# A change to a kernel

A Trainium2 kernel in raw Bass. Each change is traced through the code before it is run; then its result is given, and at the end why.

## The inputs

From the reference program:

~~~python
D_MODEL = 1024
BATCH = 1
SEQ = 256
DEPTH = 2
DEC_BATCH = 8
DEC_SEQ = 8
PAST_LEN = 2048
PAGE_SIZE = 128
N_MIXERS = 2
N_LAYERS_A = (DEPTH + 1) // 2
N_LAYERS_B = DEPTH // 2
A_HEADS = 8
A_KEY = 128
A_VAL = D_MODEL // A_HEADS
B_HEADS = 4
B_KEY = D_MODEL // 2 // B_HEADS
B_VAL = D_MODEL // B_HEADS
B_GATE_RANK = 16
B_GATE_NORMALIZER = 16.0
CHUNK = 16
MEM_LEN = 256
X_HEADS = 4
X_HEAD_DIM = D_MODEL // X_HEADS
N_EXPERTS = 16
N_GROUPS = 4
EXPERTS_PER_GROUP = N_EXPERTS // N_GROUPS
TOP_K = 2
D_EXPERT = 512
DN_ALPHA = (2 * DEPTH) ** 0.25
DN_BETA = (8 * DEPTH) ** -0.25
LN_EPS = 1e-5
RMS_EPS = 1e-6
A_IN = 2 * A_HEADS * A_KEY + A_HEADS * A_VAL + D_MODEL
B_IN = 2 * B_HEADS * B_KEY + B_HEADS * B_VAL + D_MODEL + B_GATE_RANK
kernel_name = "hgrn2_gla_memxattn_grouped_moe_step"
F32 = jnp.float32
_drawn_inputs = setup_inputs
def setup_inputs(seed: int = 0) -> dict:
    key = jax.random.key(seed)
    ks = iter(jax.random.split(key, 32))
    def nrm(shape, scale):
        return jax.random.normal(next(ks), shape, F32) * scale
    D = D_MODEL
    return {
        "x_prompt": nrm((BATCH, SEQ, D), 1.0),
        "x_sample": nrm((DEC_BATCH, DEC_SEQ, D), 1.0),
        "state_hgrn": nrm((N_LAYERS_A, DEC_BATCH, A_HEADS, A_KEY, A_VAL), 0.5),
        "state_gla": nrm((N_LAYERS_B, DEC_BATCH, B_HEADS, B_KEY, B_VAL), 1.0),
        "cache_mem_k": nrm((DEPTH, DEC_BATCH, MEM_LEN, X_HEADS, X_HEAD_DIM), 1.0),
        "cache_mem_v": nrm((DEPTH, DEC_BATCH, MEM_LEN, X_HEADS, X_HEAD_DIM), 1.0),
        "mem_prompt": nrm((BATCH, MEM_LEN, D), 1.0),
        "hgrn_w_in": nrm((N_LAYERS_A, D, A_IN), D ** -0.5),
        "hgrn_lb_logits": nrm((DEPTH + 1, A_HEADS * A_KEY), 0.1),
        "hgrn_norm_g": 1.0 + nrm((N_LAYERS_A, A_VAL), 0.02),
        "hgrn_w_out": nrm((N_LAYERS_A, A_HEADS * A_VAL, D), DN_BETA * (A_HEADS * A_VAL) ** -0.5),
        "gla_w_in": nrm((N_LAYERS_B, D, B_IN), D ** -0.5),
        "gla_w_gk2": nrm((N_LAYERS_B, B_GATE_RANK, B_HEADS * B_KEY), B_GATE_RANK ** -0.5),
        "gla_b_gk2": nrm((N_LAYERS_B, B_HEADS * B_KEY), 0.02),
        "gla_norm_g": 1.0 + nrm((N_LAYERS_B, B_VAL), 0.02),
        "gla_w_out": nrm((N_LAYERS_B, B_HEADS * B_VAL, D), DN_BETA * (B_HEADS * B_VAL) ** -0.5),
        "xattn_w_q": nrm((DEPTH, D, D), D ** -0.5),
        "xattn_w_kv": nrm((DEPTH, D, 2 * D), D ** -0.5),
        "xattn_w_o": nrm((DEPTH, D, D), DN_BETA * D ** -0.5),
        "router_w": nrm((D, N_EXPERTS), D ** -0.5),
        "router_bias": nrm((N_EXPERTS,), 0.01),
        "moe_w_gate": nrm((DEPTH, N_EXPERTS, D, D_EXPERT), D ** -0.5),
        "moe_w_up": nrm((DEPTH, N_EXPERTS, D, D_EXPERT), D ** -0.5),
        "moe_w_down": nrm((DEPTH, N_EXPERTS, D_EXPERT, D), DN_BETA * D_EXPERT ** -0.5),
        "ln_g": 1.0 + nrm((DEPTH, 3, D), 0.02),
        "ln_b": nrm((DEPTH, 3, D), 0.02),
    }
def setup_inputs(seed=0):
    import zlib
    import numpy as np
    out = dict(_drawn_inputs(seed))
    spreads = {}
    factors = {'hgrn_norm_g': 3.232, 'gla_b_gk2': 6.455, 'gla_norm_g': 8.0}
    for name, (base, spread) in spreads.items():
        noise = np.random.default_rng([zlib.crc32(name.encode()), seed]).standard_normal(out[name].shape)
        drawn = base * np.exp(spread * noise) if base else spread * noise
        out[name] = __import__('jax').numpy.asarray(drawn.astype(out[name].dtype))
    for name, factor in factors.items():
        out[name] = (out[name] * factor).astype(out[name].dtype)
    return out
~~~

## The kernel

This version passes the check below. Parts that the changes do not touch are left out, as marked.

~~~python
from contextlib import ExitStack
import concourse.bass as bass
from concourse import mybir
F32 = mybir.dt.float32
F32R = mybir.dt.float32r
I32 = mybir.dt.int32
U32 = mybir.dt.uint32
ACT = mybir.ActivationFunctionType
ALU = mybir.AluOpType
AX_X = mybir.AxisListType.X
P = 128
D = 1024
KT = D // P
LAYERS = 2
PROMPT = 256
SAMPLES, SAMPLE_T = 8, 8
NT = PROMPT + SAMPLES * SAMPLE_T
# ... lines 18 to 24 left out
ALPHA = (2 * LAYERS) ** 0.25
# ... lines 26 to 28 left out
NR, NH = 4, 3
NB = 512
GCH = 24
KV_BLOCKS = (6, 2)
IN_BLOCKS = (8, 6)
BLOCKS0 = KV_BLOCKS[0] + IN_BLOCKS[0] + 6
BLOCKS1 = BLOCKS0 + KV_BLOCKS[1] + IN_BLOCKS[1] + 6
MOE_ORDER = []
for _e in range(EPG):
    MOE_ORDER += [("gate", _e, 0), ("gate", _e, 1), ("up", _e, 0), ("up", _e, 1)]
    if _e:
        MOE_ORDER += [("down", _e - 1, 0), ("down", _e - 1, 1)]
MOE_ORDER += [("down", EPG - 1, 0), ("down", EPG - 1, 1)]
# ... lines 42 to 49 stand in the diff
    return KV_BLOCKS[0] if l == 0 else BLOCKS0 + KV_BLOCKS[1]
def kv_outs(l):
    return 16 * (KV_BLOCKS[0] + l * KV_BLOCKS[1]) // 2
def block_kind(l, n):
# ... lines 54 to 60 left out
CHUNKS0 = 2 * BLOCKS0 + KV_CHUNKS
CHUNKS1 = 2 * BLOCKS1 + 2 * KV_CHUNKS
def chunk_no(db):
    k = 2 * db
    for l in range(LAYERS):
        if db >= first_block(l) + IN_BLOCKS[l] + 4:
            k += KV_CHUNKS
    return k
def keys_no(l):
    return chunk_no(first_block(l) + IN_BLOCKS[l] + 3) + 2
def in_end(l):
    return chunk_no(first_block(l) + IN_BLOCKS[l])
# ... lines 73 to 78 left out
def split_limit(db):
    l = 0 if db < BLOCKS0 else 1
    if db < first_block(l) + IN_BLOCKS[l]:
# ... lines 82 to 84 left out
def slot_of(k):
    return (k - CHUNKS0) % NR if k < CHUNKS0 else (k - CHUNKS1) % NR
# ... lines 87 to 92 left out
def moe_loads_of(l, j):
    r = j % MR
    return (dense_loads(r, CHUNKS0 if l == 0 else CHUNKS1) if r < NR else 0) + j // MR + 1
# ... lines 96 to 98 left out
def side_start(i):
    return 4 if isinstance(i, int) and i == 0 else i * SIDES + 5
# ... lines 101 to 104 left out
def side_order(first, last):
    out = [(1 if first else -1, "cw", 0)]
    for j, (what, n) in sorted(SIDE.items()):
        if (what == "own" and not first) or (what in ("ix", "t") and last):
# ... lines 109 to 111 left out
def x_rows(db):
    n = KT // len(X_AFTER)
    return range(X_AFTER.index(db) * n, X_AFTER.index(db) * n + n) if db in X_AFTER else ()
# ... lines 115 to 130 left out
def decoder_step(nc, a):
    with ExitStack() as ctx:
# ... lines 133 to 136 left out
        with nc.sbuf_tensor("raw", [P, NR, 4, NB], F32) as raw:
            pass
        w_lo = sb("w_lo", [P, NR, 4, NB], F32R)
# ... lines 140 to 150 left out
        before = sb("before", [P, P])
# ... lines 152 to 185 left out
        ps = ctx.enter_context(nc.psum_tensor("ps", [P, 8, 512], F32))
# ... lines 187 to 194 left out
        for l in range(LAYERS):
            H, V, VB, _ = mixer_shape(l)
            own = {"q": ([P, H, NT], F32), "k": ([P, H, NT], F32), "b": ([P, H, NT], F32), "e": ([P, 4, H, NT], F32),
# ... lines 198 to 226 left out
        st_moe = stage("moe", {
# ... lines 228 to 254 left out
        x_go = sem("x_go")
# ... lines 256 to 311 left out
        def block_source(db):
            if db < KV_BLOCKS[0]:
                return a["xattn_w_kv"][db // 4], (db % 4) * NB
            l = 0 if db < BLOCKS0 else 1
            if db < first_block(l):
                return a["xattn_w_kv"][1], (4 + db - first_block(1)) * NB
            n = db - first_block(l)
# ... lines 319 to 327 left out
        def _(sp):
            def load(k, groups, src, dst=None):
                l = 0 if k < CHUNKS0 else 1
                n = k - NR - keys_no(l)
                if k >= CHUNKS0 and k - CHUNKS0 < NR:
# ... lines 333 to 335 left out
                elif k >= NR:
                    sp.wait_ge(w_used, at(k - NR + 1, groups, GCH))
# ... lines 338 to 346 left out
            def dense(first, last, groups):
                for k in range(first, last):
                    l = 0 if k < CHUNKS0 else 1
                    n = k - keys_no(l)
                    if 0 <= n < KV_CHUNKS:
                        kind, n = ("k", n) if n < BATCHES else ("v", n - BATCHES + NH)
                        load(k, groups, memory(l, kind, n), raw[:, slot_of(k)].rearrange("p (t u) c -> p t u c", u=2))
                        if (kind, n) == ("k", 3):
                            values(l, 0)
                        elif (kind, n) == ("k", BATCHES - 1):
                            values(l, 1)
                            values(l, 2)
                        elif (kind, n) == ("v", 4):
                            sp.wait_ge(at_sc, 4 * l + 3)
                            values(l, 5)
                    else:
                        k2 = k - l * KV_CHUNKS - (KV_CHUNKS if n >= KV_CHUNKS else 0)
                        w, col = block_source(k2 // 2)
                        load(k, groups, chunk_of(w, col, k2 % 2))
                        if n == KV_CHUNKS + 1:
                            sp.wait_ge(at_sc, 4 * l + 4)
                            for n in range(6, BATCHES):
                                values(l, n)
            def group(l, base, groups, g, first):
                order = [4, 5, 6, 7, 0, 1, 2, 3] + list(range(MR, GCH)) if first else range(GCH)
                for j in order:
# ... lines 373 to 375 left out
                    if isinstance(g, int):
# ... lines 377 to 380 left out
                    if first and NR <= j < MR:
                        sp.wait_ge(at_ol, 4 * (l + 1))
                    elif first and j < NR:
                        sp.wait_ge(w_used, at(base - NR + j + 1, groups, GCH))
# ... lines 385 to 398 left out
            dense(3, 2 * KV_BLOCKS[0], None)
# ... lines 400 to 402 left out
            done = 2 * KV_BLOCKS[0]
            for l in range(LAYERS):
                H, V, VB, _ = mixer_shape(l)
# ... lines 406 to 414 left out
                        sp.wait_ge(hd_qp, 2)
                    sp.dma_start(m["states"][h % 3], s_in[:, h].rearrange("b k v -> k b v")).then_inc(s0_in[h % 3], 16)
                if l == 1:
                    for part in range(2):
# ... lines 419 to 429 stand in the diff
                state_in(1)
                dense(in_end(l), in_end(l) + NR, groups)
                state_in(2)
                done = in_end(l) + NR
# ... lines 434 to 442 left out
                dense(done, last, groups)
                done = last
                group(l, last, 0 if groups is None else groups, 0, True)
                sp.wait_ge(rt_n, l + 1)
                nl = sp.value_load(n_last[0:1, 0:1], min_val=3, max_val=11)
                with sp.Fori(1, nl) as i:
                    group(l, last, i if groups is None else groups + i, i % GROUPS, False)
                group(l, last, nl if groups is None else groups + nl, GROUPS - 1, False)
                groups = nl + 1 if groups is None else groups + nl + 1
            sp.wait_ge(mo[1]["out"], nl * 16 + 16)
# ... lines 453 to 460 left out
        def _(pool):
# ... lines 462 to 471 left out
            nc.gpsimd.sem_inc(ident_made, 1)
# ... lines 473 to 517 left out
            nc.gpsimd.sem_inc(consts, 1)
            def kv_store(db):
                par = db % 2
                l, c = divmod(db if db < KV_BLOCKS[0] else 4 + 4 + db - first_block(1), 4)
                pool.wait_ge(evac[par], db // 2 + 1)
                dst = a["mem_k_prompt" if c < 2 else "mem_v_prompt"][l, 0].rearrange("(t p) h d -> p t (h d)", p=P)
                pool.dma_start(dst[:, :, (c % 2) * NB:(c % 2 + 1) * NB], kv_staged(db)).then_inc(kv_out[par], 16)
            for db in range(KV_BLOCKS[0]):
                kv_store(db)
            def load_ln(q):
                if q == 3:
                    pool.wait_ge(mo[0]["z"], nl * 3 + 5)
                    nc.gpsimd.sem_inc(x_go, 1)
# ... lines 531 to 534 left out
            def tables(l):
# ... lines 536 to 557 left out
                nc.gpsimd.sem_inc(hd_tab, 1)
# ... lines 559 to 597 left out
            def head_mask(l, h):
                n = 8 * l + h
                pool.wait_ge(hd_kl, n + 1)
                if h:
                    pool.wait_ge(hd_us, us_done(l, h))
                    pool.wait_ge(hd_carry, min(n + 2, 8 * l + mixer_shape(l)[0]))
                nc.gpsimd.tensor_tensor(masked_keys(l)[0:96], high_low_keys(l)[0:96].bitcast(F32).unsqueeze(2).to_broadcast([96, 2, 4, P]),
# ... lines 605 to 613 stand in the diff
                head_levels(l, 0)
                head_levels(l, 1)
                for nb in range(IN_BLOCKS[l]):
                    if block_kind(l, nb)[0] == "v":
                        db = first_block(l) + nb
# ... lines 619 to 636 left out
                    pool.dma_start(x_rows_out[l][1 + t * P:1 + t * P + live(t), :], x[0:live(t), t, :]).then_inc(ln_in, 16)
                pool.dma_start(x_rows_out[l][0:1, :], x[P - 1:P, 2, :]).then_inc(ln_in, 16)
                pool.wait_ge(ln_in, rows_kept(l))
                load_ln(3 * l + 2)
# ... lines 641 to 661 stand in the diff
        def _(act):
            splits = [0]
            def split(k, groups):
                r = slot_of(k)
# ... lines 666 to 675 left out
                nc.scalar.activation(hi_at(hi_slot(k)), raw_at(r), ACT.Copy).then_inc(w_high, 1)
            def split_expert(l, j, g, first):
                base = CHUNKS0 if l == 0 else CHUNKS1
                act.wait_ge(loaded[j % MR], at(16 * moe_loads_of(l, j), g, 16 * GCH // MR))
                act.wait_ge(w_used, at(base if first and j < MH else base + j - MH + 1, g, GCH))
                nc.scalar.activation(hi_at(j % MH), raw_at(j % MR), ACT.Copy).then_inc(w_high, 1)
            def split_next(n, g):
# ... lines 683 to 685 left out
                nc.scalar.activation(hi_at(hi_slot(k)), raw_at(slot_of(k)), ACT.Copy).then_inc(w_high, 1)
# ... lines 687 to 694 left out
            def transposed(u, hi, tiles, kts):
                for kt in kts:
                    act.wait_ge(xt_ps, 8 * u + kt + 1)
                    nc.scalar.activation(hi[:, kt, 0:tiles * P], ps[:, turn_bank(u, kt), 0:tiles * P], ACT.Copy).then_inc(xt_h, 1)
            def tile_rstd(q, t):
# ... lines 700 to 703 left out
                nc.scalar.activation(rs, rs, ACT.Exp, scale=-0.5).then_inc(ln_rstd, 1)
            def turned(u, t):
                n = live(t)
                per = NB // n
                for half in range(KT // per):
                    act.wait_ge(xt_ps, turns(u, t) + half + 1)
                    nc.scalar.activation(xt_hi[:, per * half:per * (half + 1), t * P:t * P + n],
                                         ps[:, turn_bank0(u, t) + half, :].rearrange("p (k s) -> p k s", s=n), ACT.Copy).then_inc(xt_h, 1)
            def layer_norm(q, u, moe=False):
                def rows_hi(t):
                    act.wait_ge(ln_done, norms(q) + t + 1)
                    nc.scalar.activation(st_moe["xn_hi"][:, t, :], x[:, t, :], ACT.Copy).then_inc(mo[q // 3]["xh"], 1)
# ... lines 716 to 728 left out
            def gate_exps(l, c):
# ... lines 730 to 734 left out
                nc.scalar.activation(e[:, 1, hs, :], e[:, 0, hs, :], ACT.Exp, scale=-gs)
                nc.scalar.activation(e[:, 3, hs, :], e[:, 3, hs, :], ACT.Exp, scale=gs)
                nc.scalar.activation(e[:, 2, hs, :], b, ACT.Exp, scale=gs)
                nc.scalar.activation(e[:, 0, hs, :], e[:, 0, hs, :], ACT.Exp, scale=gs)
                nc.scalar.activation(m["dc"][:, hs, 0:NCH], b[:, :, CH - 1:PROMPT:CH], ACT.Exp, scale=gs)
                nc.scalar.activation(m["dc"][:, hs, NCH:NCH + 8], b[:, :, PROMPT + 7:NT:8], ACT.Exp, scale=gs).then_inc(hd_e, 1)
            def head_keys(l, h):
                m, n = st_mix[l], l * 8 + h
                act.wait_ge(hd_tr, n + 1)
                nc.scalar.activation(m["kt"][:, n % 2], ps[:, 2, 0:PROMPT], ACT.Copy).then_inc(hd_kt, 1)
                if h:
                    act.wait_ge(hd_km, n)
                nc.scalar.activation(high_low_keys(l)[0:96], ps[0:96, 2, PROMPT:2 * PROMPT].rearrange("p (f k) -> p f k", f=2), ACT.Copy).then_inc(hd_kh, 1)
            def head_rows(l, h):
                V, m, n = mixer_shape(l)[1], st_mix[l], l * 8 + h
                act.wait_ge(hd_in, n + 1)
                nc.scalar.activation(m["os"][:, 0], ps[:, 5, 0:2 * V], ACT.Copy).then_inc(hd_os, 1)
            def head_mid(l, h):
# ... lines 753 to 756 left out
                nc.scalar.activation(m["st"][:, n % 2, 0:V], ps[:, 3, 0:V], ACT.Copy).then_inc(hd_mid, 1)
# ... lines 758 to 765 left out
            def head_norm(l, h):
# ... lines 767 to 771 left out
                nc.scalar.activation(m["rn"][:], ps[:, 4, 0:NT], ACT.Ln, bias=eps[:, 0:1], scale=1.0 / V).then_inc(hd_ln, 1)
                act.wait_ge(hd_ln, n + 1)
                nc.scalar.activation(m["rn"][:], m["rn"][:], ACT.Exp, scale=-0.5).then_inc(hd_r, 1)
                act.wait_ge(hd_y, n + 1)
                nc.scalar.activation(xt_hi[:, h * VB:(h + 1) * VB, 0:NT], m["y"][:], ACT.Copy).then_inc(hd_hi, 1)
            nc.scalar.preload_act_table_set("natural_log_exp_and_others")
            def memory_rows(t, half):
                act.wait_ge(xt_ps, 4 * t + 2 * half + 2)
                nc.scalar.activation(st_kv["mem_hi"][:, 4 * half:4 * half + 4, t * P:(t + 1) * P], ps[:, 4 + 2 * t + half, :].rearrange("p (k s) -> p k s", s=P),
                                     ACT.Copy).then_inc(xt_h, 2)
            def first_piece(kc):
                act.wait_ge(first_in[kc] if kc < 3 else loaded[slot_of(0)], 16)
                nc.scalar.activation(hi_at(hi_slot(0))[:, kc, :], raw_at(slot_of(0))[:, kc, :], ACT.Copy).then_inc(first_high if kc < 3 else w_high, 1)
# ... lines 785 to 793 left out
            for db in range(KV_BLOCKS[0]):
# ... lines 795 to 797 left out
                block_out(db, None, kv_staged(db), ps[:, 4 * par:4 * par + 2, :], ACT.Copy).then_inc(evac[par], 1)
# ... lines 799 to 801 left out
            nc.scalar.activation(r_hi[:], router[:], ACT.Copy).then_inc(rt_w, 1)
# ... lines 803 to 805 left out
            for l in range(LAYERS):
# ... lines 807 to 812 left out
                def decay_args():
                    act.wait_ge(mx_lr, 1)
                    nc.scalar.activation(m["lr_t"], ps[0:16, 7, 0:NT], ACT.Copy).then_inc(mx_lrc, 1)
# ... lines 816 to 818 left out
                def decay_logs():
                    act.wait_ge(mx_lrc, 5)
                    nc.scalar.activation(m["b"][:], m["b"][:], ACT.Exp, scale=-1.0).then_inc(mx_lrc, 1)
                    act.wait_ge(mx_lrc, 6)
                    nc.scalar.activation(m["b"][:], m["b"][:], ACT.Ln, bias=1.0).then_inc(mx_ln, 1)
                for nb in range(IN_BLOCKS[l]):
# ... lines 825 to 834 left out
                    elif kind == "v":
# ... lines 836 to 842 left out
                        nc.scalar.activation(m["v"][64:P, 2, c * NB:(c + 1) * NB], ps[0:64, 4 * par + 2, :], ACT.Copy).then_inc(v_high, 1)
# ... lines 844 to 851 left out
                    else:
                        if kind == "q":
                            gate_exps(1, 0)
                        block_out(db, groups, m[kind][:], four, ACT.Copy,
                                  scale=float(P) ** -0.5 if kind == "q" else 1.0).then_inc(evac[par], 1)
# ... lines 857 to 866 left out
                db = first_block(l) + IN_BLOCKS[l]
# ... lines 868 to 874 left out
                for c in range(2):
                    d2 = db + 2 + c
                    b4 = 4 * (d2 % 2)
                    block_out(d2, groups, t_["q"][:, 4 * c:4 * c + 4, :], ps[:, b4:b4 + 4, 0:PROMPT], ACT.Copy)
                    nc.scalar.activation(t_["qs"][:, 4 * c:4 * c + 4, :, 0:8], ps[:, b4:b4 + 4, PROMPT:NT].rearrange("p c (b i) -> p c b i", b=8),
                                         ACT.Copy).then_inc(evac[d2 % 2], 1)
                def keys_out(n):
                    for s in (0, 2):
# ... lines 883 to 885 left out
                        nc.scalar.activation(t_["kt"][:, n % KT_SLOTS, 2 * s:2 * s + 2, :], ps[:, key_bank(n, s), :].rearrange("p (b m) -> p b m", b=2),
                                             ACT.Copy).then_inc(at_ka, 1)
                def exps(t, banks):
                    act.wait_ge(at_max, 4 * l + t + 1)
                    s = ps[:, banks:banks + 2, :].rearrange("p a (b m) -> p (a b) m", b=2)
                    for hh in range(XH):
                        ins = nc.scalar.activation(t_["p"][:, t, hh, :], s[:, hh, :], ACT.Exp,
                                                   bias=t_["mx"][:, t, hh:hh + 1], scale=float(D // XH) ** -0.5,
                                                   accum_out=t_["sum"][:, t, hh:hh + 1])
                    ins.then_inc(at_exp, 1)
                def prompt_pt(r):
                    act.wait_ge(at_pt, 8 * l + r + 1)
                    nc.scalar.activation(t_["pt"][:, r % 2, :, (r // 2) * P:(r // 2 + 1) * P],
                                         ps[:, (0, 1, 6, 7)[r], :].rearrange("p (h q) -> p h q", h=XH), ACT.Copy).then_inc(at_pta, 1)
                def samples_pt(r):
                    act.wait_ge(at_pt, 8 * l + 4 + 2 * r + 1)
                    nc.scalar.activation(t_["pts"][:, r, 0], ps[:, 6 - 2 * r, :].rearrange("p (h s) -> p h s", h=XH), ACT.Copy).then_inc(at_pta, 1)
                def rows_out(r):
# ... lines 904 to 907 left out
                    nc.scalar.activation(t_["rows"][:, r, 0:NB], ps[:, 6 - 2 * r, :], ACT.Copy).then_inc(at_ona, 1)
                def rows_back(r):
                    act.wait_ge(at_ot, 2 * l + r + 1)
                    nc.scalar.activation(xt_hi[:, :, PROMPT + 32 * r:PROMPT + 32 * r + 32].rearrange("p k (b i) -> p k b i", b=4),
                                         ps[:, 2 + 4 * r:4 + 4 * r, :].rearrange("p a (k b i) -> p (a k) b i", k=4, b=4)[:, :, :, 0:8],
                                         ACT.Copy).then_inc(at_oh, 1)
# ... lines 914 to 928 left out
                for c in range(2):
                    act.wait_ge(at_pv, 2 * l + c + 1)
                    nc.scalar.activation(xt_hi[:, 4 * c:4 * c + 4, 0:PROMPT], ps[:, 2 - 2 * c:4 - 2 * c, :].rearrange("p a (b q) -> p (a b) q", b=2),
                                         ACT.Copy).then_inc(at_oh, 1)
# ... lines 933 to 945 left out
                m, s = st_moe, mo[l]
# ... lines 947 to 950 left out
                nc.scalar.activation(m["rt"][:], ps[0:EXPERTS, 4, 0:TILES * P], ACT.Copy).then_inc(rt_c, 1)
                act.wait_ge(rt_ps, 2 * l + 2)
                nc.scalar.activation(m["sc"][:].rearrange("p t e -> p (t e)"), ps[:, 5, 0:TILES * EXPERTS], ACT.Exp, scale=-1.0).then_inc(rt_e, 1)
                for j in range(2, MH):
                    split_expert(l, j, g0, True)
                def side(i, what, n, k, bank_no=7):
                    if what in ("own", "ix"):
# ... lines 958 to 960 left out
                    if what == "cw":
                        nc.scalar.activation(m["cw"][:], bank[:, 0:EPG], ACT.Copy).then_inc(s["read"], 1)
                    elif what == "g":
                        nc.scalar.activation(m["xg"][:, n * NB:(n + 1) * NB], bank, ACT.Copy).then_inc(s["read"], 1)
                    else:
                        nc.scalar.activation(xt_hi[:, 4 * n:4 * n + 4, 0:P], bank.rearrange("p (k s) -> p k s", k=4), ACT.Copy).then_inc(s["xgh"], 1)
                def row_sums(i):
                    act.wait_ge(s["z"], i * 3)
                    nc.scalar.activation(m["aside"][:], x[:, 0, :], ACT.Copy, scale=-1.0 / D, accum_out=mean_var[:, 0, 0:1]).then_inc(s["zs"], 1)
                    act.wait_ge(s["zs"], i * 4)
                    nc.scalar.activation(m["aside"][:], x[:, 0, :], ACT.Square, bias=mean_var[:, 0, 0:1], accum_out=mean_var[:, 0, 1:2]).then_inc(s["zs"], 1)
                def row_rstd(i):
                    act.wait_ge(s["zs"], i * 4 + 1)
# ... lines 974 to 986 stand in the diff
                            if j == GU_LAST[e]:
                                act.wait_ge(w_used, at(base + j + 1, g, GCH))
                                act.wait_ge(s["h"], i * EPG + e + 1)
                                nc.scalar.activation(m["sil"][:], ps[:, 2 * (e % 2), :], ACT.Silu).then_inc(s["sil"], 1)
                        if j in T_AFTER:
                            e = T_AFTER[j]
                            act.wait_ge(s["t"], i * EPG + e + 1)
                            nc.scalar.activation(m["ht_hi"][:, e % 2], ps[:, 6, :].rearrange("p (k s) -> p k s", k=4), ACT.Copy).then_inc(s["hth"], 1)
# ... lines 995 to 1007 stand in the diff
                    side(0, what, n, k + 1, bank)
                base = CHUNKS0 if l == 0 else CHUNKS1
                visit(0, True, False)
                act.wait_ge(rt_n, l + 1)
                nl = act.value_load(n_last[0:1, 0:1], min_val=3, max_val=11)
                with act.Fori(1, nl) as i:
                    visit(i, False, False)
                visit(nl, False, True)
                groups = nl + 1 if groups is None else groups + nl + 1
                nc.scalar.preload_act_table_set("natural_log_exp_and_others")
                row_sums(nl + 1)
                row_rstd(nl + 1)
                def kv_block_out(db):
                    par = db % 2
                    block_out(db, groups, kv_staged(db), ps[:, 4 * par:4 * par + 2, :], ACT.Copy).then_inc(evac[par], 1)
                if l == 0:
# ... lines 1024 to 1026 left out
                    kv_block_out(BLOCKS0)
# ... lines 1028 to 1032 left out
                    kv_block_out(BLOCKS0 + 1)
        @block.vector
        def _(dve):
# ... lines 1036 to 1062 left out
            def add_tile(db, t, c):
                n = live(t)
                cols = x[0:n, t, c * NB:(c + 1) * NB]
                ins = nc.vector.scalar_tensor_tensor(out=cols, in0=cols, scalar=ALPHA, in1=ps[0:n, 4 * (db % 2) + t, :],
                                                     op0=ALU.mult, op1=ALU.add)
                if t == 2:
                    link(ins)
                    ins = nc.vector.tensor_tensor(cols, cols, ps[64:P, 4 * (db % 2) + t, :], ALU.add)
# ... lines 1071 to 1087 left out
            def tile_norm(q, t):
                n = live(t)
                link(nc.vector.bn_aggr(mean_var[0:n, t, :], stats[0:n, t, :]))
                nc.vector.tensor_scalar(rstd[0:n, t:t + 1], mean_var[0:n, t, 1:2], LN_EPS, None, ALU.add).then_inc(ln_var, 1)
# ... lines 1092 to 1096 left out
                nc.vector.scalar_tensor_tensor(out=xt, in0=xt, scalar=rstd[0:n, t:t + 1], in1=ln_gb[0:n, 1, :],
                                               op0=ALU.mult, op1=ALU.add).then_inc(ln_done, 1)
# ... lines 1099 to 1169 left out
            for l in range(LAYERS):
# ... lines 1171 to 1176 left out
                def scan(hh):
                    nc.vector.tensor_tensor_scan(m["b"][:, hh, :], carry[:], m["b"][:, hh, :], 0.0, ALU.mult, ALU.add).then_inc(mx_scan, 1)
# ... lines 1179 to 1209 left out
                for nb in range(IN_BLOCKS[l]):
# ... lines 1211 to 1226 left out
                    elif l == 1 and kind == "gate" and c == 0:
                        dve.wait_ge(evac[0], first_block(1) // 2 + 2)
                        dve.wait_ge(evac[1], first_block(1) // 2 + 2)
# ... lines 1230 to 1232 left out
                    if kind == "f":
# ... lines 1234 to 1239 left out
                        nc.vector.tensor_scalar(m["k"][:, hs, :], m["b"][:, hs, :], -1.0, 1.0, ALU.mult, ALU.add).then_inc(mx_fg, 1)
                    if kind == "v":
                        dve.wait_ge(v_high, 2 * l + c + 1)
                        cols = m["v"][64:P, 2, c * NB:(c + 1) * NB]
                        nc.vector.tensor_tensor(cols, cols, ps[64:P, 4 * par + 2, :], ALU.add).then_inc(evac[par], 1)
# ... lines 1245 to 1283 left out
                def head_squares(h):
                    dve.wait_ge(hd_sq, 8 * l + h + 1)
                    nc.vector.tensor_tensor(m["sq"][:, 0], m["sq"][:, 0], m["sq"][:, 1], ALU.add).then_inc(hd_sa, 1)
# ... lines 1287 to 1296 left out
                def head_end(h):
# ... lines 1298 to 1302 left out
                    nc.vector.scalar_tensor_tensor(out=st[:, V:2 * V], in0=st[:, 0:V], scalar=m["d128"][:, h, 1:2],
                                                   in1=ps[:, 3, V:2 * V], op0=ALU.mult, op1=ALU.add).then_inc(hd_end, 1)
# ... lines 1305 to 1431 left out
                m, s = st_moe, mo[l]
# ... lines 1433 to 1441 left out
                link(V_.tensor_tensor(m["sel"][:], m["sc"][:], r_bias[:].unsqueeze(1).to_broadcast([P, TILES, EXPERTS]), ALU.add))
                sel = m["sel"][:].rearrange("p t (g e) -> p t g e", g=GROUPS)
                V_.tensor_tensor(m["pair"][:, :, :, 0:3], sel[:, :, :, 0:3], sel[:, :, :, 1:4], ALU.add)
                V_.tensor_tensor(m["pair"][:, :, :, 3:5], sel[:, :, :, 0:2], sel[:, :, :, 2:4], ALU.add)
                link(V_.tensor_tensor(m["pair"][:, :, :, 5:6], sel[:, :, :, 0:1], sel[:, :, :, 3:4], ALU.add))
# ... lines 1447 to 1460 left out
                link(V_.tensor_scalar(m["r1"][:], m["r1"][:], BIG, -BIG, ALU.mult, ALU.add))
                link(V_.tensor_tensor(m["sel"][:], m["sel"][:], m["r1"][:], ALU.add))
# ... lines 1463 to 1465 left out
                link(V_.tensor_tensor(m["p2"][:], m["pos"][:], m["p2"][:], ALU.add))
                link(V_.tensor_scalar(m["pos"][:], m["pos"][:], 256.0, 384.0, ALU.is_ge, ALU.mult))
                link(V_.tensor_tensor(m["p2"][:], m["p2"][:], m["pos"][:], ALU.add))
                link(V_.tensor_tensor(m["p2"][:], m["p2"][:], g_base[:].unsqueeze(1).to_broadcast([P, TILES, GROUPS]), ALU.add))
                link(V_.tensor_tensor(m["p2"][:], m["p2"][:], m["g"][:], ALU.mult))
                link(V_.tensor_reduce(u_slot[:], m["p2"][:], AX_X, ALU.add))
                link(V_.tensor_scalar(u_slot[:], u_slot[:], -1.0, None, ALU.add))
# ... lines 1473 to 1478 left out
                link(V_.tensor_tensor(m["mc"][:], m["mc"][:], m["mc2"][:], ALU.add))
                link(V_.tensor_scalar(m["mc"][:], m["mc"][:], float(GROUPS - 1), None, ALU.add))
# ... lines 1481 to 1485 left out
                V_.tensor_scalar(u_slot[:], u_slot[:], -float(P), None, ALU.add).then_inc(s["p"], 1)
                def side(i, what, n, k, bank_no=7):
                    bank = ps[:, bank_no, :]
                    if what == "own":
                        dve.wait_ge(s["side"], k)
                        V_.tensor_copy(row_ix[:], bank[:, 0:1]).then_inc(s["read"], 1)
                    elif what == "ix":
                        dve.wait_ge(s["side"], k)
                        V_.tensor_copy(row_ix[:], bank[:, 0:1]).then_inc(s["read"], 1)
                    elif what == "t":
                        dve.wait_ge(s["xgh"], 2 * i + n + 3)
                        V_.tensor_tensor(xt_lo[:, 4 * n:4 * n + 4, 0:P], bank.rearrange("p (k s) -> p k s", k=4),
                                         xt_hi[:, 4 * n:4 * n + 4, 0:P].bitcast(F32), ALU.subtract).then_inc(s["read"], 1)
                def rows_taken(i):
                    if not isinstance(i, int):
                        dve.wait_ge(s["out"], i * 16)
                    V_.tensor_copy(row_out[:], row_ix[:])
                def next_pick(i, first):
                    dve.wait_ge(s["side"], side_start(i) + (2 if first else 1))
                    dve.wait_ge(s["p"], i * 2 + 2)
                    for t in range(TILES):
                        ins = V_.tensor_scalar(m["pick"][:, t, :], slot_no[:], u_slot[:, t:t + 1], None, ALU.is_equal)
                    ins.then_inc(s["p"], 1)
                    dve.wait_ge(s["p"], i * 2 + 3)
                    V_.tensor_scalar(u_slot[:], u_slot[:], -float(P), None, ALU.add).then_inc(s["p"], 1)
# ... lines 1511 to 1518 stand in the diff
                                            op0=ALU.add, op1=ALU.mult).then_inc(s["z"], 1)
                def row_norm(i):
                    dve.wait_ge(s["zs"], i * 4 + 3)
                    dve.wait_ge(s["z"], i * 3 + 1)
                    V_.scalar_tensor_tensor(out=x[:, 1, :], in0=x[:, 1, :], scalar=rstd[:, 0:1], in1=ln_gb[:, 1, :],
                                            op0=ALU.mult, op1=ALU.add).then_inc(s["z"], 1)
                def visit(i, first, last_one):
                    g = i if groups is None else groups + i
                    if not first:
                        row_sum(i, g)
                    uses = side_order(first, last_one)
                    for j in range(GCH):
# ... lines 1531 to 1540 left out
                        for k, (jj, what, n) in enumerate(uses):
                            if max(jj, 0) == j:
                                side(i, what, n, side_start(i) + k + 1)
                        if j == PICK_AFTER:
                            rows_taken(i)
                            if not last_one:
                                next_pick(i, first)
                        if j + MH < GCH or not last_one:
# ... lines 1549 to 1556 stand in the diff
                link(V_.tensor_reduce(m["gm"][:], m["sel"][:], AX_X, ALU.max))
                first_of(m["r2"][:], m["sel"][:], m["gm"][:], e_rank[:], EXPERTS)
                link(V_.tensor_scalar(m["r1"][:], m["r2"][:], -2 * BIG, None, ALU.mult))
                link(V_.tensor_tensor(m["sel"][:], m["sel"][:], m["r1"][:], ALU.add))
                link(V_.tensor_reduce(m["gm"][:], m["sel"][:], AX_X, ALU.max))
                first_of(m["r3"][:], m["sel"][:], m["gm"][:], e_rank[:], EXPERTS)
                link(V_.tensor_tensor(m["r2"][:], m["r2"][:], m["r3"][:], ALU.add))
                link(V_.tensor_tensor(m["r2"][:], m["r2"][:], m["sc"][:], ALU.mult))
                link(V_.tensor_reduce(m["gm"][:], m["r2"][:], AX_X, ALU.add))
                link(V_.reciprocal(m["gm"][:], m["gm"][:]))
                link(V_.tensor_tensor(m["r2"][:], m["r2"][:], m["gm"][:].unsqueeze(2).to_broadcast([P, TILES, EXPERTS]), ALU.mult))
                for t in range(TILES):
                    ins = V_.tensor_reduce(comb4[:, t, :], m["r2"][:, t, :].rearrange("p (g e) -> p e g", g=GROUPS), AX_X, ALU.add)
# ... lines 1570 to 1575 left out
                nl = dve.value_load(n_last[0:1, 0:1], min_val=3, max_val=11)
                with dve.Fori(1, nl) as i:
                    visit(i, False, False)
                visit(nl, False, True)
                groups = nl + 1 if groups is None else groups + nl + 1
                row_sum(nl + 1, groups)
                row_gain(nl + 1)
                row_norm(nl + 1)
                if l == 0:
# ... lines 1585 to 1587 left out
                    split_ahead(BLOCKS0, groups)
# ... lines 1589 to 1595 left out
                    split_ahead(BLOCKS0 + 1, groups)
        @block.tensor
        def _(pe):
# ... lines 1599 to 1622 left out
            def memory_chunk(db, groups, half, first, last):
                k = chunk_no(db) + half
                if first == 0:
                    pe.wait_ge(w_low, at(k + 1, groups, GCH))
                for kc in range(first, last):
# ... lines 1628 to 1630 left out
            def dense(db, groups, mode, tiles=TILES):
                par = db % 2
                if db >= 2:
                    pe.wait_ge(evac[par], db // 2)
                for half in range(2):
                    k = chunk_no(db) + half
                    if k == 0:
                        pe.wait_ge(xt_l, 6)
                    else:
                        pe.wait_ge(w_low, at(k + 1, groups, GCH))
                    if k == 1:
                        pe.wait_ge(xt_l, 8)
                    r, rh = slot_of(k), hi_slot(k)
                    for kc in range(4):
                        kt = 4 * half + kc
                        if k == 0:
                            pe.wait_ge(first_low if kc < 3 else w_low, kc + 1 if kc < 3 else 1)
                        start, stop = kt == 0, kt == KT - 1
                        if db < KV_BLOCKS[0]:
                            ins = memory_products(db, r, rh, kc, kt)
                        elif mode == "T":
                            for n in range(4):
                                cols = slice(n * P, (n + 1) * P)
                                ins = three(ps[:, 4 * par + n, 0:NT], w_hi[:, rh, kc, cols], w_lo[:, r, kc, cols],
                                            xt_hi[:, kt, 0:NT], xt_lo[:, kt, 0:NT], start, stop, True)
                        else:
                            for t in range(tiles):
                                ins = tile_products(par, r, rh, kc, kt, t)
                    ins.then_inc(w_used, 1)
# ... lines 1660 to 1767 left out
            def head_inter(l, h):
# ... lines 1769 to 1772 left out
                else:
                    pe.wait_ge(evac[1], (first_block(l) + IN_BLOCKS[l]) // 2)
# ... lines 1775 to 1779 left out
            def head_output(l, h):
                H, V, VB, _ = mixer_shape(l)
# ... lines 1782 to 1821 left out
            def head_mean(l, h):
                H, V, VB, _ = mixer_shape(l)
# ... lines 1824 to 1852 left out
            for l in range(LAYERS):
                H, V, VB, _ = mixer_shape(l)
# ... lines 1855 to 2056 left out
                def side(i, what, n, k, bank_no=7):
                    if bank_no == 7:
                        pe.wait_ge(s["read"], k - 1)
                    elif what == "t":
                        pe.wait_ge(s["read"], n + 1)
# ... lines 2062 to 2080 left out
                            ins = nc.tensor.transpose(ps[:, bank_no, kc * P:(kc + 1) * P], m["xg"][:, n * NB + kc:(n + 1) * NB:4], ident[:])
                    ins.then_inc(s["side"], 1)
                def visit(i, first, last_one):
# ... lines 2084 to 2087 left out
                    for j, (what, e, half) in enumerate(MOE_ORDER):
# ... lines 2089 to 2097 left out
                        if first and j < 2:
                            pe.wait_ge(s["read"], 3 + j)
# ... lines 2100 to 2126 left out
                nl = pe.value_load(n_last[0:1, 0:1], min_val=3, max_val=11)
# ... lines 2128 to 2182 left out
~~~

## The check

Each version is built for the chip and then run in the instruction-level simulator with its race detector on. The run must end, and the outputs must be finite and agree with the reference within bounds. A version can fail by a data race, a semaphore race, a deadlock, NaN or inf, wrong values, a read of memory that it has not written, or a refusal by the build. The simulator fills memory that was never written with NaN and refuses most reads of bytes that still belong to an earlier tile.

## Change 1, to the kernel above

~~~diff
--- before.py
+++ after.py
@@ -42,8 +42,9 @@
 GU_LAST = [MOE_ORDER.index(("up", e, 1)) for e in range(EPG)]
 T_AFTER = {GU_LAST[1] - 2: 0, GU_LAST[1] + 4: 1, GU_LAST[2] + 4: 2, GU_LAST[3] + 1: 3}
 MR, MH = 8, 4
-SIDE = {5: ("own", 0), 14: ("ix", 0), 20: ("t", 0), 21: ("t", 1)}
-PICK_AFTER = 12
+SIDE = {5: ("own", 0), 15: ("ix", 0), 20: ("t", 0), 21: ("t", 1)}
+PICK_AFTER = 14
+NORM_AFTER = (8, 10)
 def mixer_shape(l):
     return (8, 128, 1, 1.0) if l == 0 else (4, 256, 2, 1.0 / GATE_NORM)
 def first_block(l):
@@ -419,11 +420,11 @@
                         sp.wait_ge(mem_in[part], 32)
                         sp.dma_start(late_mem[part].bitcast(F32), mem_rows_kept[part]).then_inc(mem_in[part], 16)
                 if l == 1:
-                    dense(done, done + NR, groups)
+                    dense(done, done + NR + 2, groups)
                     sp.wait_ge(mo[0]["out"], groups * 16)
                     for t in range(TILES):
                         sp.dma_start(x[0:live(t), t, :], x_next[0][1 + t * P:1 + t * P + live(t), :]).then_inc(x_in, 16)
-                    done += NR
+                    done += NR + 2
                 dense(done, in_end(l), groups)
                 sp.wait_ge(mx_scan, 8 * l + H)
                 state_in(0)
@@ -605,9 +606,11 @@
                                         mask4[0:96].unsqueeze(1).unsqueeze(3).to_broadcast([96, 2, 4, P]), ALU.mult).then_inc(hd_km, 1)
             for l in range(LAYERS):
                 H, V, VB, _ = mixer_shape(l)
+                if l:
+                    kv_store(BLOCKS0)
                 load_ln(3 * l)
-                for db in range(BLOCKS0, first_block(l)):
-                    kv_store(db)
+                if l:
+                    kv_store(BLOCKS0 + 1)
                 tables(l)
                 pool.wait_ge(hd_kp, (0, 2, 3)[l + 1])
                 pool.wait_ge(hd_qp, (0, 2, 3)[l + 1])
@@ -641,21 +644,31 @@
                 s = mo[l]
                 def gather(i):
                     pool.wait_ge(s["read"], side_start(i) + (3 if isinstance(i, int) else 2))
-                    pool.wait_ge(s["xa"], i + 1)
                     nc.gpsimd.sem_inc(x_go, 1)
                     nc.gpsimd.indirect_dma_start(st_moe["xg"][:], None, x_rows_out[l][:, :],
                                                  bass.IndirectOffsetOnAxis(ap=row_ix[:, 0:1], axis=0)).then_inc(s["xg_in"], 16)
+                def keep_rows(i):
+                    if isinstance(i, int):
+                        pool.wait_ge(s["read"], 2)
+                    else:
+                        pool.wait_ge(s["read"], side_start(i))
+                        pool.wait_ge(s["z"], i * 3)
+                    nc.gpsimd.sem_inc(x_go, 1)
+                    nc.gpsimd.tensor_copy(st_moe["xa"][:], st_moe["xg"][:]).then_inc(s["xa"], 1)
                 def scatter(i):
                     pool.wait_ge(s["z"], i * 3 + 2)
                     nc.gpsimd.sem_inc(x_go, 1)
                     nc.gpsimd.indirect_dma_start(x_next[l][:, :], bass.IndirectOffsetOnAxis(ap=row_out[:, 0:1], axis=0),
                                                  x[:, 1, :], None).then_inc(s["out"], 16)
+                keep_rows(0)
                 gather(0)
                 pool.wait_ge(rt_n, l + 1)
                 nl = pool.value_load(n_last[0:1, 0:1], min_val=3, max_val=11)
                 with pool.Fori(1, nl) as i:
+                    keep_rows(i)
                     scatter(i)
                     gather(i)
+                keep_rows(nl)
                 scatter(nl)
                 scatter(nl + 1)
         @block.scalar
@@ -974,13 +987,8 @@
                     nc.scalar.activation(rstd[:, 0:1], mean_var[:, 0, 1:2], ACT.Ln, bias=ln_eps[:, 0:1], scale=1.0 / D).then_inc(s["zs"], 1)
                     act.wait_ge(s["zs"], i * 4 + 2)
                     nc.scalar.activation(rstd[:, 0:1], rstd[:, 0:1], ACT.Exp, scale=-0.5).then_inc(s["zs"], 1)
-                def own_rows_scaled():
-                    nc.scalar.activation(m["xa"][:], m["xg"][:], ACT.Copy, scale=ALPHA).then_inc(s["xa"], 1)
                 def visit(i, first, last_one):
                     g = i if groups is None else groups + i
-                    if not first:
-                        row_sums(i)
-                        own_rows_scaled()
                     uses = side_order(first, last_one)
                     for j in range(GCH):
                         for e in range(EPG):
@@ -995,13 +1003,14 @@
                         for k, (jj, what, n) in enumerate(uses):
                             if max(jj, 0) == j:
                                 side(i, what, n, side_start(i) + k + 1)
-                        if first and j == 2:
-                            own_rows_scaled()
                         if j + MH < GCH or not last_one:
                             split_expert(l, j + MH, g, False)
                         elif l == 0 and j + MH - GCH < NH:
                             split_next(j + MH - GCH, g)
-                        if not first and j == 0:
+                        if not first and j == 1:
+                            row_sums(i)
+                        if not first and j == 8:
+                            nc.scalar.preload_act_table_set("natural_log_exp_and_others")
                             row_rstd(i)
                             nc.scalar.preload_act_table_set("silu_and_others")
                 for k, (what, n, bank) in enumerate((("g", 0, 7), ("g", 1, 6), ("t", 0, 2), ("t", 1, 3))):
@@ -1511,8 +1520,8 @@
                 def row_sum(i, g):
                     dve.wait_ge(w_used, at(base, g, GCH))
                     dve.wait_ge(s["xa"], i)
-                    V_.tensor_tensor(x[:, 0, :].rearrange("p (a c) -> p a c", a=2), ps[:, 4:6, :],
-                                     m["xa"][:].rearrange("p (a c) -> p a c", a=2), ALU.add).then_inc(s["z"], 1)
+                    V_.scalar_tensor_tensor(out=x[:, 0, :].rearrange("p (a c) -> p a c", a=2), in0=m["xa"][:].rearrange("p (a c) -> p a c", a=2),
+                                            scalar=ALPHA, in1=ps[:, 4:6, :], op0=ALU.mult, op1=ALU.add).then_inc(s["z"], 1)
                 def row_gain(i):
                     dve.wait_ge(s["zs"], i * 4)
                     V_.scalar_tensor_tensor(out=x[:, 1, :], in0=x[:, 0, :], scalar=mean_var[:, 0, 0:1], in1=ln_gb[:, 0, :],
@@ -1549,8 +1558,8 @@
                             split_expert(base + j + MH, j + MH, g)
                         elif l == 0 and j + MH - GCH < NH:
                             split_next(j + MH - GCH, g)
-                        if not first and j < 2:
-                            (row_gain, row_norm)[j](i)
+                        if not first and j in NORM_AFTER:
+                            (row_gain, row_norm)[NORM_AFTER.index(j)](i)
                 split_expert(base + 1, 1, g0)
                 for n in range(2):
                     side(-1, "t", n, 3 + n, 2 + n)
~~~

### Trace

1. The hunks, in order.
 - Constants: "ix" side use from j=14 to j=15, `PICK_AFTER` from 12 to 14, new `NORM_AFTER = (8, 10)`.
 - SP: for l=1, `dense` loads two more chunks before the wait on `mo[0]["out"]` and the reload of `x`.
 - Pool start of layer: `kv_store(BLOCKS0)` goes ahead of `load_ln(3)`, and `kv_store(BLOCKS0 + 1)` stays after it.
 - Pool MoE: new `keep_rows` copies `xg` to `xa` and increments `s["xa"]`; `gather` loses its wait on `s["xa"]`.
 - ACT: `own_rows_scaled` is gone, `row_sums` runs at j=1, `row_rstd` at j=8 between two table preloads.
 - DVE: `row_sum` multiplies `xa` by ALPHA itself from banks 4 and 5; `row_gain` and `row_norm` run at j=8 and j=10.

2. Counts of `s["read"]`. The setup gives g, g, t, t, so 4, which is `side_start(0)`. Visit 0 reads cw 5, own 6, ix 7, t 8, t 9. A later visit reads cw, ix, t, t, so SIDES must be 4 and `side_start(1)` is 9. `gather(0)` waits for 7 and `gather(1)` for 11, in each case the ix copy into `row_ix`. Moving ix to 15 keeps the sorted order own, ix, t, t, so no count shifts.

3. Does `keep_rows(0)` see complete rows? It waits for read 2. The "g" copies come from ACT in order. The first "t" read on DVE needs `xgh` 1, which ACT raises only after both g copies in its strict FIFO. Two increments therefore mean both halves of `xg`.

4. `xa` across trips. `keep_rows(0)` gives xa=1, and `row_sum(1)` waits for 1. `keep_rows(1)` waits for read 9 and z 3. The z sequence fits the printed waits: `row_sum(i)` makes 3i, gain 3i+1, norm 3i+2, and the end value 3(nl+1)+2 equals `nl * 3 + 5`. So `xa` is overwritten only after `row_sum(1)` has read it, and then reaches 2. The last trip, `keep_rows(nl)`, gives nl+1, which `row_sum(nl + 1)` awaits.

5. Are the copied rows the right ones? At read 9 both "t" uses of the rows fetched by `gather(0)` are finished, so `xg` holds visit 1's rows. `gather(1)` cannot be issued earlier, since it follows in Pool's program. The value ALPHA*xa + PSUM equals the old sum.

6. Is the copy's read of `xg` ordered before the next gather's write? The removed line was `pool.wait_ge(s["xa"], i + 1)`. No printed chain goes from the completion of `keep_rows(i)` to read `side_start(i)+2`: DVE waits only for `xa` i in that visit. What remains is Pool's program order: copy, `scatter(i)` with its wait on z 3i+2, the wait on the ix read at j=15, a `sem_inc`, then the gather. The Trainium skill on GPSIMD says that completion does not hold back the next Pool instruction, each Q7 being free to run on. By that statement alone the hazard is a write after a read with no semaphore. In its favour, the DMA is Pool's own instruction, descriptors are generated on its cores, and the copy was issued most of a visit earlier. In visit 0 the copy waits for read 2 and the gather for read 7. How the detector treats a Pool read followed by a Pool-issued DMA is not printed. This stays open as the main doubt.

7. Statistics. zs goes 4i, 4i+1 in `row_sums`, 4i+2, 4i+3 in `row_rstd`. `row_gain` waits for 4i and `row_norm` for 4i+3. `row_sums(i)` waits for z 3i, so the previous gain and norm have read `mean_var` and `rstd`. `row_sum(i)` overwrites `x[:, 0, :]` after `row_norm(i-1)` has waited for the last ACT step of that visit. That closes these buffers.

8. Can DVE and ACT block each other? GU_LAST is 3, 7, 13, 19. DVE at j=10 needs ACT's j=8, which needs the silu at j=7 and PE's chunk 8. Those weights were split by DVE at j=4. DVE has issued splits through j=14 before `row_norm`. No cycle appears in the printed lines.

9. `x[:, 1, :]` and `row_out`. `rows_taken(i)` at j=14 waits for out 16i, meaning `scatter(i)` has landed. `scatter(i)` needs z 3i+2 from j=10, earlier on DVE; with `PICK_AFTER` after 10 this works. `row_gain(i+1)` then writes freely. `row_out` takes `row_ix` at 14, before ix overwrites it at 15. In the last visit `rows_taken` still runs, so `scatter(nl + 1)` has its indices.

10. Tables. The silu at 7 precedes the load of the log/exp set at j=8, and silu is back before 13. Copy and Square at j=1 run with the silu set: the Trainium skill on ScalarE lists cheap functions as filler in every set, and the old code computed the same sums there.

11. Operands. `scalar_tensor_tensor` has one PSUM input and one SBUF input, legal for DVE. Pool's copy is SBUF to SBUF. The stage layout is left out, so whether `xa` shares bytes with `aside` or router scratch cannot be read; the names are separate.

12. SP's two extra loads. For chunks CHUNKS0+4 and +5 the waits ask for `w_used` of CHUNKS0 and +1, the two chunks of block BLOCKS0=20. Block 20 is a K/V projection of the memory, not of `x`. ACT calls `kv_block_out(BLOCKS0)` early, before block 21. The PE lines are left out, but the "+2" stops exactly at block 20, so no wait on block 21 arises.

13. Pool's `kv_store(20)` waits for evac[0] 11, given by that same ACT call. For a cycle, block 20 would have to need `load_ln(3)`, whose parameters serve layer 1's first norm, later. Block 21 keeps its place after it. For l=0 the old range was empty, matching `if l`.

14. Weighing. Counts, values and the moved statistics close. The riskiest new access is the gather's write to `xg` after Pool's own copy has read it; it rests on Pool's queue order and the ix wait at j=15, not on a semaphore. Smaller doubts are the hidden stage layout and the PE order around block 20. No certain fault is found; the forecast is a pass, with a data race on `xg` or `xa` as the likeliest failure.

Verdict before the run: it passes the check (chance of passing: 62 in 100).

### Result

The version failed with a data race.

~~~text
RaceCondition: Single-core race (core 0)
WRITE(moe_xg) without proper synchronization with prior op READ(moe_xg) which is Pool instruction #145, but this WRITE is only synchronized with Pool instructions through #136. The current op is SDMA packets on SWDGE queue 0 (qPoolDynamic) engines 0,1,2,3,4,5,6,7,8,9,10,11,12,13,14,15 (#26 on engine 0).
Prior Instruction I-1340 :  PL TensorCopy out=[dt.float32@moe_xa_set:[[1024, 128], [1, 1024]]] in=[dt.float32@moe_xg_set:[[1024, 128], [1, 1024]]]  update:S[mo0_xa]++1
Current Instruction I-1345 :  PL DMACopy out=[dt.float32@moe_xg_set:[[1024, 128], [1, 1024]]] in=[dt.float32@x_rows_0_set:[[1024, 321], [1, 1024]], dt.int32@row_ix_set:[[1, 128], [1, 1]], R[Pool_last_index_1343]] queue=qPoolDynamic mode=Copy oob_is_err=True cce_op=AluOpType.bypass single_packet=False ant_dge_precooked=False  update:S[mo0_xg_in]+=16
~~~

## Trying a fix

Step 6 found it: the message's READ is `keep_rows`' copy of `moe_xg` (Pool #145, `mo0_xa`++1), unfinished for certain when `gather` writes. The gather is ordered through #136 only, so it must wait for `s["xa"]` at `i + 1`.

~~~diff
--- before.py
+++ after.py
@@ -645,4 +645,5 @@
                 def gather(i):
                     pool.wait_ge(s["read"], side_start(i) + (3 if isinstance(i, int) else 2))
+                    pool.wait_ge(s["xa"], i + 1)
                     nc.gpsimd.sem_inc(x_go, 1)
                     nc.gpsimd.indirect_dma_start(st_moe["xg"][:], None, x_rows_out[l][:, :],
~~~

`keep_rows(i)` always precedes `gather(i)` and raises `s["xa"]` to `i + 1`, so the wait is satisfiable and covers the copy's read in visit 0 and in the loop. The next increment follows on Pool, so no count moves and no cycle arises. The remaining risk is a second fault that this one hid, such as the stage layout around `xa` or the order around block 20, since the run stopped in layer 0. Chance of passing: 75 in 100.

The patched version passed the check.

The run confirms that the restored wait on `s["xa"]` cures the race in both layers and for every visit the check ran; the patched version was not run on a chip. It keeps the whole move and gives up only a gather issued before the copy ends. "unfinished for certain" is too strong: the message says the write lacks an ordering after the read, not that the copy was still running.

## Why change 1 failed

The message bears out the rule that Pool's program order does not cover a Pool copy's read followed by a Pool-issued DMA that overwrites its source. The Trainium skill on GPSIMD agrees: completion gates only what waits on the semaphore, and the cores run on separately. In the passing kernel ACT made the copy, and `pool.wait_ge(s["xa"], i + 1)` ordered it before the gather.

On a chip. Whether a chip is exposed too was not measured.

The trace in hindsight. Step 6 quoted the removed wait, found that "no printed chain goes from the completion of `keep_rows(i)` to read `side_start(i)+2`", and cited the right statement about Q7 cores. It then set against it that the DMA is "Pool's own instruction" and that the copy was "issued most of a visit earlier". Neither is an order for the detector: elapsed time is not a semaphore, and the DMA's being Pool's own instruction is not one either.

The printed lines gave ground enough for the doubt: after the copy's `.then_inc(s["xa"], 1)` no Pool wait named that increment before the gather, and read 7 comes from DVE's ix copy, which does not itself wait for it. Some PE lines behind that ix use are left out; the message settles that they give no order either. Step 14 then let the access rest on "Pool's queue order" and forecast a pass, while naming a race on `xg` or `xa` as the likeliest failure. The patched version adds the one wait that this doubt called for.

These counts hold on recount: reads 7 and 11, z up to `nl * 3 + 5`, evac[0] at 11.

To carry over. When a copy moves onto Pool and a wait on its semaphore is deleted, check that a later Pool-issued DMA overwriting the copy's source is still ordered after the copy's completion, by a wait that covers it, direct or through a chain, or by an explicit drain; for the detector, queue order and a long gap give no such order.
